# A change to a kernel

A Trainium2 kernel in raw Bass. Each change is traced through the code before it is run; then its result is given, and at the end why.

## The inputs

From the reference program:

~~~python
D_MODEL = 1024
BATCH = 1
SEQ = 256
DEPTH = 1
SSM_EXPAND = 1
D_INNER = SSM_EXPAND * D_MODEL
SSM_HEAD_DIM = 64
SSM_HEADS = D_INNER // SSM_HEAD_DIM
SSM_GROUPS = 4
D_STATE = 128
CONV_K = 4
CONV_DIM = D_INNER + 2 * SSM_GROUPS * D_STATE
SSD_CHUNK = 128
DT_MIN = 1e-3
DT_MAX = 1e-1
NSA_HEAD_DIM = 64
NSA_HEADS = D_MODEL // NSA_HEAD_DIM
NSA_GROUPS = 4
NSA_REP = NSA_HEADS // NSA_GROUPS
NSA_WIDTH = NSA_HEADS * NSA_HEAD_DIM
NSA_KV_WIDTH = NSA_GROUPS * NSA_HEAD_DIM
CMP_BLOCK = 32
CMP_STRIDE = 16
CMP_HIDDEN = 2 * NSA_HEAD_DIM
SEL_BLOCK = 64
SEL_TOPN = 8
WINDOW = 256
Q_BLOCK = 64
N_EXPERTS = 32
TOP_K = 4
D_EXPERT = D_MODEL
SWIGLU_ALPHA = 1.702
SWIGLU_LIMIT = 7.0
NORM_EPS = 1e-5
IN_WIDTHS = (
    D_INNER,
    CONV_DIM,
    SSM_HEADS,
    NSA_WIDTH,
    NSA_KV_WIDTH, NSA_KV_WIDTH,
    NSA_KV_WIDTH, NSA_KV_WIDTH,
    NSA_KV_WIDTH, NSA_KV_WIDTH,
    3 * NSA_HEADS,
    2 * D_MODEL,
)
IN_DIM = int(sum(IN_WIDTHS))
~~~

The reference program's inputs, by name, type and shape:

~~~text
x: float32 [1, 256, 1024]
mix_norm_w: float32 [1, 1024]
w_in: float32 [1, 1024, 7744]
conv_w: float32 [1, 4, 2048]
conv_b: float32 [1, 2048]
dt_bias: float32 [1, 16]
a_log: float32 [1, 16]
d_skip: float32 [1, 16]
ssm_norm_w: float32 [1, 1024]
cmp_pos_k: float32 [1, 32, 64]
cmp_w1_k: float32 [1, 2048, 128]
cmp_w2_k: float32 [1, 128, 64]
cmp_pos_v: float32 [1, 32, 64]
cmp_w1_v: float32 [1, 2048, 128]
cmp_w2_v: float32 [1, 128, 64]
w_branch_ssm: float32 [1, 1024, 1024]
w_branch_nsa: float32 [1, 1024, 1024]
w_out: float32 [1, 1024, 1024]
ffn_norm_w: float32 [1, 1024]
router_w: float32 [1, 1024, 32]
router_b: float32 [1, 32]
w_gate_up: float32 [1, 32, 1024, 2048]
b_gate_up: float32 [1, 32, 2048]
w_down: float32 [1, 32, 1024, 1024]
b_down: float32 [1, 32, 1024]
final_norm_w: float32 [1024]
~~~

## The kernel

This version passes the check below. Parts that the changes do not touch are left out, as marked.

~~~python
from contextlib import ExitStack
import concourse.bass as bass
from concourse import mybir
F32 = mybir.dt.float32
I32 = mybir.dt.int32
U32 = mybir.dt.uint32
F32R = mybir.dt.float32r
ALU = mybir.AluOpType
ACT = mybir.ActivationFunctionType
AX = mybir.AxisListType
P = 128
D = 1024
SEQ = 256
T = SEQ // P
KT = D // P
HEADS = 16
GROUPS = 4
REP = HEADS // GROUPS
DH = 64
CMP_BLOCK, CMP_STRIDE = 32, 16
NCMP = (SEQ - CMP_BLOCK) // CMP_STRIDE + 1
EXPERTS = 32
TOPK = 4
EPS = 1e-5
NEG = -1e30
CAP = 64
RING = 12
STREAM = 4
EXTRA = 4
SPLITS = 3
SLOT = 2048
OFF_Z, OFF_XBC, OFF_DT, OFF_Q = 0, 1024, 3072, 3088
OFF_KC, OFF_VC, OFF_KS, OFF_VS, OFF_KW, OFF_VW = 4112, 4368, 4624, 4880, 5136, 5392
OFF_NG, OFF_MG = 5648, 5696
UNITS = ([("xbc", m) for m in range(8)] + [("small", 0), ("kc", 0), ("vc", 0), ("ks", 0), ("kw", 0),
# ... lines 36 to 38 left out
NU = len(UNITS)
SPLIT_UNITS = [u for u, (kind, _) in enumerate(UNITS) if kind not in ("w1k", "w1v")]
# ... lines 41 to 43 left out
    def unit(kind, m=0):
        out.extend([("H", u[(kind, m)]), ("P", u[(kind, m)])])
# ... lines 46 to 113 left out
TOKENS = token_order()
def hybrid_block(nc, x, mix_norm_w, w_in, conv_w, conv_b, dt_bias, a_log, d_skip, ssm_norm_w,
# ... lines 116 to 118 left out
    with ExitStack() as ctx:
        def sb(name, shape, dt=F32):
            return ctx.enter_context(nc.sbuf_tensor(name, shape, dt))
        def sem(name):
            return ctx.enter_context(nc.semaphore(name))
        def part(t, off, *dims):
            n = 1
            for d in dims:
                n *= d
            names = "abcde"[:len(dims)]
            rank = len(t.shape) - 1
            flat = t[:] if rank == 1 else t[:].rearrange(
                "p " + " ".join("wxyz"[:rank]) + " -> p (" + " ".join("wxyz"[:rank]) + ")")
            v = flat[:, off:off + n]
            if len(dims) == 1:
                return v
            return v.rearrange("p (" + " ".join(names) + ") -> p " + " ".join(names),
                               **{c: d for c, d in zip(names[1:], dims[1:])})
        def at_place(name, shape, place, dt=F32R):
            return nc.alloc_sbuf_tensor_at(name, shape, dt, offset=place)
        ring_at = -(-nc.sbuf_base // 32) * 32
        ring = sb("ring", [P, RING, SLOT])
        X = sb("X", [P, T, D])
        ht_at = -(-nc.sbuf_base // 32) * 32
        HT = sb("HT", [P, KT, SEQ])
        XC = sb("XC", [P, 16, SEQ])
        yv_at = -(-nc.sbuf_base // 32) * 32
        YV = sb("YV", [P, 8, SEQ])
        zs_at = -(-nc.sbuf_base // 32) * 32
        ZS = sb("ZS", [P, 8, SEQ])
        XDT = sb("XDT", [P, 3 * D])
        st_at = -(-nc.sbuf_base // 32) * 32
        ST = sb("ST", [P, D])
        E = sb("E", [P, 2, 512])
        GM = sb("GM", [P, 2, P])
        ec_at = -(-nc.sbuf_base // 32) * 32
        EC = sb("EC", [P, 2, 512])
        CTE = sb("CTE", [P, 2, 512])
        TH = sb("TH", [P, 2, 512])
        QT = sb("QT", [P, 8, SEQ])
        KD = sb("KD", [P, 2, GROUPS, SEQ])
        VT = sb("VT", [P, 2, T, 256])
        PR = sb("PR", [P, P])
        PC = sb("PC", [P, P])
        PH = sb("PH", [P, 96])
        IDN = sb("IDN", [P, P])
        UPP = sb("UPP", [P, P])
        UST = sb("UST", [P, P])
        ONE = sb("ONE", [P, P])
        CM = sb("CM", [P, 256])
        CMC = sb("CMC", [P, T, 16])
        IOI = sb("IOI", [P, P], I32)
        IOT = sb("IOT", [P, P])
        EIO = sb("EIO", [P, EXPERTS])
        TH3 = sb("TH3", [P, 3])
        HM = sb("HM", [P, 8])
        W2K = sb("W2K", [P, 2, DH])
        W2V = sb("W2V", [P, DH])
        DTB = sb("DTB", [P, HEADS])
        ALG = sb("ALG", [P, HEADS])
        DCOL = sb("DCOL", [P, 8])
        RB = sb("RB", [P, EXPERTS])
        SM = sb("SM", [P, T, 64])
        DT = sb("DT", [P, 8, T, HEADS])
        ADT = sb("ADT", [P, T, HEADS])
        CS = sb("CS", [P, T, HEADS])
        DE = sb("DE", [P, HEADS])
        NG = sb("NG", [P, T, 48])
        ss = sb("ss", [P, 8])
        HID = sb("HID", [P, 2, GROUPS, 16])
        BDK = sb("BDK", [P, GROUPS, 2, 16])
        AMX = sb("AMX", [P, 3, 4, 4])
        slot_at = [ring_at + 4 * SLOT * i for i in range(RING)]
        HTL = at_place("HTL", [P, KT, SEQ], slot_at[STREAM])
        OTL = at_place("OTL", [P, KT, SEQ], slot_at[STREAM + 1])
        WH = [at_place(f"WH{i}", [P, SLOT], slot_at[STREAM + 2 + i]) for i in range(SPLITS)]
        WL = [at_place(f"WL{i}", [P, SLOT], slot_at[STREAM + 2 + SPLITS + i]) for i in range(SPLITS)]
        HTH = at_place("HTH", [P, KT, SEQ], ht_at)
        OTH = at_place("OTH", [P, KT, SEQ], zs_at)
        YSH = at_place("YSH", [P, KT, SEQ], ec_at)
        YSL = at_place("YSL", [P, KT, SEQ], yv_at)
        HTHF, HTLF, OTHF, YSHF = [t[:].bitcast(F32) for t in (HTH, HTL, OTH, YSH)]
        WHF = [t[:].bitcast(F32) for t in WH]
        extra = [part(XDT, D, SLOT), at_place("extra1", [P, SLOT], st_at, F32)[:],
                 at_place("extra2", [P, SLOT], ec_at, F32)[:], part(XC, SLOT, SLOT)]
        VBD = part(ST, 0, 2, 8, DH)
        PCS = part(E, 0, T, HEADS, 16)
        PCT = part(E, 512, T, 2, P)
        CSR = part(EC, 512, 512)
        BTK = part(ZS, 0, GROUPS, P)
        HIDT = part(ST, 0, 5, P)
        KCP = EC[:].rearrange("p h (m j) -> p h m j", j=8)
        VCP = CTE[:].rearrange("p h (m j) -> p h m j", j=8)
        CST = part(GM, 0, 6, T, HEADS)
        RW_ = part(GM, 0, KT, EXPERTS)
        HVR = part(CTE, 0, 2, 2, REP, 16)
        KC2 = part(ZS, 0, GROUPS, SEQ)
        VC2 = part(ZS, 1024, GROUPS, SEQ)
        HN = part(ZS, 0, T, D)
        OT = part(ZS, 0, 8, SEQ)
        GA = part(XC, 0, T, 2048)
        SQ = EC
        SP = [part(XDT, 0, 2, 2, 256), part(XDT, 1024, 2, 2, 256), part(TH, 0, 2, 2, 256)]
        PTS = part(XDT, 2048, 2, 512)
        MG = GA[:, :, 0:D]
        H2 = part(XC, 0, T, D)
        H2T = part(XC, 2048, KT, SEQ)
        WFF = part(YV, 0, D)
        WFN = part(YV, 1024, D)
        BGU = part(KD, 0, 2048)
        BDN = part(VT, 0, D)
        XTS = part(ZS, 0, KT, 2, CAP)
        SGA = part(ZS, 1024, 512)
        GBU = part(ZS, 1536, 512)
        LBU = part(HT, 0, 512)
        ABU = part(HT, 512, 512)
        ATS = part(HT, 1024, 4, P)
        YSB = part(HT, 1536, 512)
        CTS = part(QT, 0, 2, T, P)
        SPR = part(QT, 512, T, 2, CAP)
        CPR = part(QT, 768, T, 2, P)
        OHE = part(QT, 1280, 2, CAP)
        C2 = part(QT, 1408, 2, T, 2)
        SLT = part(QT, 1424, T, EXPERTS)
        CW = part(QT, 1488, T, EXPERTS)
        MSK = part(QT, 1552, T, EXPERTS)
        LG = part(QT, 1616, T, EXPERTS)
        MX8 = part(QT, 1680, T, 8)
        CWT = part(QT, 1712, T, P)
        OH4 = part(XDT, 0, T, TOPK, EXPERTS)
        OW4 = part(XDT, 256, T, TOPK, EXPERTS)
        RT = part(XDT, 512, 16, T, 8)
        SQX = part(XC, 2048, T, D)
        RJ = part(ring, 0, T, D)
        IX8 = sb("IX8", [P, T, 8], U32)
        RCI = sb("RCI", [P, 1], I32)
        psum = ctx.enter_context(nc.psum_tensor("psum", [P, 8, 512], F32))
        ring_full = [sem(f"ring_full{i}") for i in range(RING)]
        extra_full = [sem(f"extra_full{i}") for i in range(EXTRA)]
        unit_done = sem("unit_done")
        wh_ready, wl_ready, ys_high, ys_ready, ht_low, mt_low, ot_high = [sem(n) for n in (
            "wh_ready wl_ready ys_high ys_ready ht_low mt_low ot_high").split()]
        proj_free = [sem(f"proj_free{i}") for i in range(3)]
        (x_in, rows_in, small_in, late_in, const_done, dve_own, act_own, pool_own, hn_ready, ht_full,
         ht_act, ht_dve, par_full, par_ready, hv_done, th_ready, th_used, xd_done, sm_ready, dt_e, dt_w,
# ... lines 264 to 283 left out
            "prep_done xte_full xte_ready gu_read ct_full ct_ready y_ready o_full o_read g_ready "
            "sig_ready act_ready at_full at_ready zero_ready").split()]
        loads = {u: 2 if UNITS[u][0] == "small" else 1 for u in range(NU)}
        full_at, slot_total = {}, [0] * RING
        for u in range(NU):
            slot_total[u % STREAM] += 16 * loads[u]
            full_at[u] = slot_total[u % STREAM]
# ... lines 291 to 298 left out
        def slot_view(u, *dims):
            return part(ring, (u % STREAM) * SLOT, *dims)
        def bank(b, *dims, off=0):
            n = 1
            for d in dims:
                n *= d
            v = psum[:, b, off:off + n]
            if len(dims) == 1:
                return v
            names = "abcde"[:len(dims)]
            return v.rearrange("p (" + " ".join(names) + ") -> p " + " ".join(names),
                               **{c: d for c, d in zip(names[1:], dims[1:])})
        at_unit = {x: n for n, x in enumerate(UNITS)}
        def taken(eng, kind, m=0):
            u = at_unit[(kind, m)]
            eng.wait_ge(proj_free[bank_of[u]], freed[u] + 1)
        class Own:
            def __init__(self, eng, s):
                self.eng, self.s, self.n = eng, s, 0
            def mark(self, ins):
                self.n += 1
                ins.then_inc(self.s, 1)
            def settle(self):
                self.eng.wait_ge(self.s, self.n)
        EX2 = EXPERTS // 2
        def rounds(eng):
            eng.wait_ge(round_ready, 1)
            r = eng.value_load(RCI[0:1, 0:1], min_val=1, max_val=4)
            return r
        block = ctx.enter_context(nc.Block())
        @block.sync
        def _(sp):
            sp.dma_start(X[:], x[0].rearrange("(t p) d -> p t d", p=P)).then_inc(x_in, 16)
            def w_cols(w, c0, n):
                return w[0, :, c0:c0 + n].rearrange("(k p) n -> p k n", p=P)
            first = {"z": OFF_Z, "xbc": OFF_XBC, "q": OFF_Q, "kc": OFF_KC, "vc": OFF_VC, "ks": OFF_KS,
                     "vs": OFF_VS, "kw": OFF_KW, "vw": OFF_VW, "mg": OFF_MG}
            for u, (kind, m) in enumerate(UNITS):
# ... lines 337 to 346 left out
                elif kind in ("w1k", "w1v"):
                    w1 = cmp_w1_k if kind == "w1k" else cmp_w1_v
                    sp.dma_start(slot_view(u, 16, P), w1[0].rearrange("(k p) n -> p k n", p=P)).then_inc(full, 16)
                else:
                    w = {"bs": w_branch_ssm, "bn": w_branch_nsa, "wo": w_out}.get(kind, w_in)
                    sp.dma_start(slot_view(u, KT, 256), w_cols(w, first.get(kind, 0) + 256 * m, 256)
                                 ).then_inc(full, 16)
            def load(e, s, j):
                own_slot = s == 1 and j < EXTRA
                dst = extra[j] if own_slot else part(ring, j * SLOT, SLOT)
                if j < 8:
                    src = w_gate_up[0, e, P * j:P * j + P, :].rearrange("(k p) n -> p k n", p=P)
                    dst = dst.rearrange("p (k n) -> p k n", k=1)
                else:
                    src = w_down[0, e, 256 * (j - 8):256 * (j - 8) + 256, :].rearrange("(k p) n -> p k n", p=P)
                    dst = dst.rearrange("p (k n) -> p k n", k=2)
                sp.dma_start(dst, src).then_inc(extra_full[j] if own_slot else ring_full[j], 16)
            for j in range(RING):
                if j < STREAM:
                    last = max(u for u in range(NU) if u % STREAM == j)
                    sp.wait_ge(wl_ready, SPLIT_UNITS.index(last) + 1)
                elif j == STREAM + 1:
                    sp.wait_ge(unit_done, at_unit[("bn", 3)] + 1)
                else:
                    sp.wait_ge(unit_done, NU)
                load(0, 0, j)
            for j in range(RING):
                if j < EXTRA:
                    if j in (0, 1):
                        sp.wait_ge(pv_read, 16)
                    elif j == 2:
                        sp.wait_ge(unit_done, at_unit[("bs", 3)] + 1)
                    else:
                        sp.wait_ge(rt_full, 1)
                else:
                    sp.wait_ge(unit_done, NU + j + 1)
                load(1, 1, j)
            r = rounds(sp)
            with sp.Fori(1, r * EX2) as i:
                for s in range(2):
                    for j in range(RING):
                        if j < EXTRA:
                            sp.wait_ge(unit_done, i * (2 * RING) + (NU + (s - 2) * RING + j + 1))
                        else:
                            sp.wait_ge(unit_done, i * (2 * RING) + (NU + (s - 1) * RING + j + 1))
                        load((i % EX2) * 2 + s, s, j)
            sp.wait_ge(norm_ready, 1)
            sp.dma_start(out[0].rearrange("(t p) d -> p t d", p=P), RJ).then_inc(stored, 16)
            sp.wait_ge(stored, 16)
        @block.gpsimd
        def _(pool):
# ... lines 398 to 440 left out
            for kind, k in TOKENS:
# ... lines 442 to 472 left out
                elif kind == "RW":
                    b, nk = k % 3, P * (k // 8 + 1)
                    pool.wait_ge(w_ready, k + 1)
                    v = SP[b][:, :, :, 0:nk]
                    g.tensor_tensor(v, v, AMX[:, b, 3].rearrange("p (h y) -> p h y", h=2).unsqueeze(3)
                                    .to_broadcast([P, 2, 2, nk]), ALU.mult).then_inc(p_ready, 1)
            pool.wait_ge(slot_ready, 1)
            own.mark(g.memset(YSB, 0.0))
            own.mark(g.memset(CTS[:, 1], 0.0))
            own.settle()
            pool.sem_inc(zero_ready, 1)
        @block.tensor
        def _(pe):
            mm = nc.tensor.matmul
            def tr(o, i):
                return nc.tensor.transpose(o, i, IDN[:, :])
            pe.wait_ge(const_done, 1)
# ... lines 490 to 736 left out
                ins.then_inc(h2t_full, 1)
            pe.wait_ge(h2t_act, 2)
            pe.wait_ge(h2t_dve, 2)
            pe.wait_ge(late_in, 16 * 5)
            for t in range(T):
                for k in range(KT):
                    ins = mm(bank(7, EXPERTS, off=EXPERTS * t), H2T[:, k, P * t:P * t + P], RW_[:, k, :],
                             start=(k == 0), stop=(k == KT - 1))
            ins.then_inc(rt_full, 1)
            pe.wait_ge(msk_ready, 1)
            mm(bank(3, EXPERTS), UST[:], MSK[:, 0], start=True, stop=True)
            mm(bank(3, EXPERTS, off=32), ONE[:], MSK[:, 0], start=True, stop=False)
            mm(bank(3, EXPERTS, off=32), UST[:], MSK[:, 1], start=False, stop=True)
            mm(bank(3, EXPERTS, off=64), ONE[:], MSK[:, 0], start=True, stop=False)
            mm(bank(3, EXPERTS, off=64), ONE[:], MSK[:, 1], start=False, stop=True).then_inc(rk_full, 1)
            for t in range(T):
                ins = tr(bank(4, T, P)[0:EXPERTS, t], CW[:, t])
            ins.then_inc(cwt_full, 1)
            def gather():
                for k in range(KT):
                    for t in range(T):
                        ins = mm(bank(5 + k // 4, P, off=P * (k % 4)), H2[:, t, P * k:P * k + P],
                                 SPR[:, t].rearrange("p a b -> p (a b)"), start=(t == 0), stop=(t == T - 1))
                ins.then_inc(xte_full, 1)
            def combine(n, s):
                pe.wait_ge(o_read, n * 2 + 1)
                for t in range(T):
                    for h in range(2):
                        r = slice(64 * h, 64 * h + 64)
                        ins = mm(psum[:, 3 + 2 * t + h, :], CTS[r, 1 - s, t], YSB[r, :], start=True, stop=True)
                    ins.then_inc(o_full, 1)
            pe.wait_ge(prep_done, 1)
            gather()
            pe.wait_ge(cwt_full, 2)
            for t in range(T):
                if t:
                    pe.wait_ge(acc_ready, t)
                for h in range(2):
                    ins = mm(psum[:, 3 + h, :], CWT[0:EXPERTS, t], BDN[0:EXPERTS, 512 * h:512 * h + 512],
                             start=True, stop=True)
                ins.then_inc(bd_full, 1)
            pe.wait_ge(zero_ready, 1)
            r = rounds(pe)
            with pe.Fori(0, r * EX2) as i:
                for s in range(2):
# ... lines 782 to 787 left out
                        mm(psum[64 * (c % 2):64 * (c % 2) + 64, c // 2, :], OHE[0:EXPERTS, s],
                           BGU[0:EXPERTS, 512 * c:512 * c + 512], start=True, stop=False)
                    for k in range(KT):
                        if k >= EXTRA:
                            w = part(ring, k * SLOT, SLOT)
                            pe.wait_ge(ring_full[k], n * 16 + (slot_total[k] + 16))
                        elif s == 0:
                            w = part(ring, k * SLOT, SLOT)
                            pe.wait_ge(ring_full[k], i * 16 + (slot_total[k] + 16))
                        else:
                            w = extra[k]
                            pe.wait_ge(extra_full[k], i * 16 + 16)
                        for c in range(4):
                            ins = mm(psum[64 * (c % 2):64 * (c % 2) + 64, c // 2, :], XTS[:, k, s],
                                     w[:, 512 * c:512 * c + 512], start=False, stop=(k == KT - 1))
                        ins.then_inc(unit_done, 1)
                    pe.wait_ge(at_ready, n + 1)
                    for t in range(T):
# ... lines 806 to 813 left out
                    ins.then_inc(at_full, 1)
                    pe.wait_ge(at_ready, n + 2)
                    for k in range(KT):
                        slot = 8 + k // 2
                        if s == 1 and k == 4:
                            pe.wait_ge(prep_done, i + 2)
                            pe.wait_ge(o_read, n * 2 + 3)
                            gather()
                        if k % 2 == 0:
                            pe.wait_ge(ring_full[slot], n * 16 + (slot_total[slot] + 16))
                        q, hf = k // 4, (k // 2) % 2
                        lhs = ATS[:, 2 * q + k % 2, 64 * hf:64 * hf + 64]
                        for h in range(2):
                            ins = mm(psum[64 * h:64 * h + 64, 2, :], lhs,
                                     ring[:, slot, 1024 * (k % 2) + 512 * h:1024 * (k % 2) + 512 * h + 512],
                                     start=(k == 0), stop=(k == KT - 1))
                        if k % 2:
                            ins.then_inc(unit_done, 1)
            pe.wait_ge(y_ready, r * EXPERTS + 1)
            pe.wait_ge(ct_ready, r * EXPERTS)
            combine(r * EXPERTS, 0)
        @block.scalar
        def _(act):
# ... lines 837 to 860 left out
            def split(u):
                i = SPLIT_UNITS.index(u)
                act.wait_ge(ring_full[u % STREAM], full_at[u])
                if i >= SPLITS:
                    act.wait_ge(unit_done, SPLIT_UNITS[i - SPLITS] + 1)
                n = KT * (64 if UNITS[u][0] == "small" else 256)
                a(WH[i % SPLITS][:, 0:n], slot_view(u, n), ACT.Copy).then_inc(wh_ready, 1)
# ... lines 868 to 1008 left out
            act.wait_ge(mg_ready, 4)
            act.wait_ge(unit_done, NU - 4)
            act.dma_start(RW_, router_w[0].rearrange("(k p) e -> p k e", p=P)).then_inc(late_in, 16)
            act.dma_start(WFF, ffn_norm_w[0].partition_broadcast(P)).then_inc(late_in, 16)
            act.dma_start(WFN, final_norm_w.partition_broadcast(P)).then_inc(late_in, 16)
            act.dma_start(BGU[0:EXPERTS, :], b_gate_up[0]).then_inc(late_in, 16)
            act.dma_start(BDN[0:EXPERTS, :], b_down[0]).then_inc(late_in, 16)
            act.wait_ge(x2_ready, 4)
            for t in range(T):
                a(SQX[:, t], X[:, t], ACT.Square, accum_out=ss[:, t:t + 1]).then_inc(ss_ready, 1)
# ... lines 1019 to 1029 left out
            def tokens_in():
                for b in range(2):
                    ins = a(XTS[:, 4 * b:4 * b + 4].rearrange("p a b c -> p (a b c)"), psum[:, 5 + b], ACT.Copy)
                ins.then_inc(xte_ready, 1)
            act.wait_ge(xte_full, 1)
            tokens_in()
            act.wait_ge(zero_ready, 1)
            act.sem_inc(y_ready, 1)
            act.sem_inc(at_ready, 1)
            r = rounds(act)
            with act.Fori(0, r * EX2) as i:
                for s in range(2):
# ... lines 1042 to 1046 left out
                    act.wait_ge(at_full, n + 1)
                    a(ATS.rearrange("p a b -> p (a b)"), psum[:, 7], ACT.Copy).then_inc(at_ready, 1)
                    if s == 1:
                        act.wait_ge(xte_full, i + 2)
                        tokens_in()
                    act.wait_ge(unit_done, n * RING + (NU + RING))
                    a(YSB, psum[:, 2], ACT.Copy).then_inc(y_ready, 1)
            act.wait_ge(final_in, 1)
            for t in range(T):
# ... lines 1056 to 1059 left out
        def _(dve):
            own = Own(dve, dve_own)
            v = nc.vector
            def inv_rms(n, done):
                dve.wait_ge(ss_ready, 2 * n)
                done(v.tensor_scalar(ss[:, 0:2], ss[:, 0:2], 1.0 / D, EPS, ALU.mult, ALU.add))
                dve.wait_ge(sq_root, n)
                own.mark(v.reciprocal(ss[:, 4:6], ss[:, 2:4]))
                own.settle()
# ... lines 1069 to 1079 left out
            def split(u):
                i = SPLIT_UNITS.index(u)
                dve.wait_ge(wh_ready, i + 1)
                n = KT * (64 if UNITS[u][0] == "small" else 256)
                v.tensor_tensor(WL[i % SPLITS][:, 0:n], slot_view(u, n), WHF[i % SPLITS][:, 0:n], ALU.subtract
                                ).then_inc(wl_ready, 1)
# ... lines 1086 to 1370 left out
                        dve.wait_ge(pv_full, k)
                    v.tensor_copy(PTS[:, 1, 0:n], psum[:, 6, 0:n]).then_inc(pt_dve, 1)
            inv_rms(2, lambda ins: ins.then_inc(lg_ready, 1))
            dve.wait_ge(late_in, 16 * 5)
            for t in range(T):
                v.scalar_tensor_tensor(out=H2[:, t], in0=X[:, t], scalar=ss[:, 4 + t:5 + t], in1=WFF,
                                       op0=ALU.mult, op1=ALU.mult).then_inc(h2_ready, 1)
# ... lines 1378 to 1391 left out
            own.settle()
            v.tensor_copy(RT[:, 0], IX8[:]).then_inc(mx_ready, 1)
            dve.wait_ge(mx_ready, 1)
            for t in range(T):
                for q in range(TOPK):
                    own.mark(v.tensor_scalar(OH4[:, t, q], EIO[:], RT[:, 0, t, q:q + 1], None, ALU.is_equal))
            own.settle()
            for t in range(T):
                own.mark(v.tensor_reduce(MSK[:, t], OH4[:, t].rearrange("p q e -> p e q"), AX.X, ALU.add))
            dve.wait_ge(te_ready, 1)
            for t in range(T):
                own.mark(v.reciprocal(RT[:, 4, t, 0:1], RT[:, 3, t, 0:1]))
            own.settle()
# ... lines 1405 to 1408 left out
                own.mark(v.tensor_tensor(OW4[:, t], OH4[:, t], RT[:, 5, t, 0:TOPK].unsqueeze(2)
                                         .to_broadcast([P, TOPK, EXPERTS]), ALU.mult))
            own.settle()
            for t in range(T):
                own.mark(v.tensor_reduce(CW[:, t], OW4[:, t].rearrange("p q e -> p e q"), AX.X, ALU.add))
            own.settle()
            dve.sem_inc(msk_ready, 1)
            dve.wait_ge(rk_full, 1)
            own.mark(v.tensor_scalar(MSK, MSK, -1e4, 1e4, ALU.mult, ALU.add))
            own.mark(v.tensor_reduce(RT[:, 6, 0, 0:1], bank(3, EXPERTS, off=64), AX.X, ALU.max))
# ... lines 1419 to 1425 left out
            own.settle()
            dve.sem_inc(round_ready, 1)
            dve.sem_inc(slot_ready, 1)
            dve.wait_ge(cwt_full, 1)
            own.mark(v.tensor_copy(CWT[0:EXPERTS], bank(4, T, P)[0:EXPERTS]))
            own.settle()
            dve.sem_inc(cwt_full, 1)
            def prepare(e0, settled, base):
                cols = bass.ds(e0, 2)
                def go(k, ins):
                    ins.then_inc(dve_own, 1)
                    return ins
                v.tensor_copy(C2[:, 0], SLT[:, :, cols]).then_inc(dve_own, 1)
                v.tensor_copy(C2[:, 1], CW[:, :, cols]).then_inc(dve_own, 1)
                v.tensor_copy(OHE[0:EXPERTS], IDN[0:EXPERTS, cols].unsqueeze(2)
                              .to_broadcast([EXPERTS, 2, CAP])).then_inc(dve_own, 1)
                dve.wait_ge(dve_own, base + 3)
                v.tensor_scalar(SLT[:, :, cols], SLT[:, :, cols], float(-CAP), None, ALU.add).then_inc(dve_own, 1)
                for t in range(T):
                    for s in range(2):
                        v.tensor_scalar(SPR[:, t, s], IOT[:, 0:CAP], C2[:, 0, t, s:s + 1], None, ALU.is_equal
                                        ).then_inc(dve_own, 1)
                        v.tensor_scalar(CPR[:, t, s], IOT[:], C2[:, 0, t, s:s + 1], C2[:, 1, t, s:s + 1],
                                        ALU.is_equal, ALU.mult).then_inc(dve_own, 1)
                dve.wait_ge(dve_own, base + 12)
                dve.sem_inc(prep_done, 1)
            PREP = 12
            prepare(0, None, own.n)
            for t in range(T):
                dve.wait_ge(bd_full, t + 1)
                xo = X[:, t].rearrange("p (a b) -> p a b", a=2)
                v.tensor_tensor(xo, xo, psum[:, 3:5, :], ALU.add).then_inc(acc_ready, 1)
            dve.wait_ge(acc_ready, T)
            base = own.n + PREP
            per = PREP + 2
            dve.sem_inc(gu_read, 1)
            dve.sem_inc(o_read, 1)
            r = rounds(dve)
            with dve.Fori(0, r * EX2) as i:
                for s in range(2):
                    n = i * 2 + s
                    dve.wait_ge(unit_done, n * RING + (NU + 8))
                    gu = psum[:, 0:2, :].rearrange("p q (f two) -> p q f two", two=2)
                    v.tensor_scalar(GBU.rearrange("p (q f) -> p q f", q=2), gu[:, :, :, 0], 7.0, None, ALU.min
                                    ).then_inc(g_ready, 1)
                    v.tensor_scalar(LBU.rearrange("p (q f) -> p q f", q=2), gu[:, :, :, 1], 7.0, -7.0,
                                    ALU.min, ALU.max).then_inc(gu_read, 1)
                    dve.wait_ge(sig_ready, n + 1)
                    v.tensor_tensor(GBU, GBU, SGA, ALU.mult).then_inc(dve_own, 1)
# ... lines 1475 to 1478 left out
                    for t in range(T):
                        dve.wait_ge(o_full, n * 2 + (t + 1))
                        xo = X[:, t].rearrange("p (a b) -> p a b", a=2)
                        v.tensor_tensor(xo, xo, psum[:, 3 + 2 * t:5 + 2 * t, :], ALU.add).then_inc(o_read, 1)
                    if s == 1:
                        dve.wait_ge(ct_full, n + 1)
                        prepare(((i + 1) % EX2) * 2, None, i * per + (base + 2))
            nexp = r * EXPERTS
            for t in range(T):
                dve.wait_ge(o_full, nexp * 2 + (t + 1))
                xo = X[:, t].rearrange("p (a b) -> p a b", a=2)
                v.tensor_tensor(xo, xo, psum[:, 3 + 2 * t:5 + 2 * t, :], ALU.add).then_inc(o_read, 1)
            dve.wait_ge(o_read, nexp * 2 + 3)
            dve.sem_inc(final_in, 1)
# ... lines 1493 to 1502 left out
_INS = ['x', 'mix_norm_w', 'w_in', 'conv_w', 'conv_b', 'dt_bias', 'a_log', 'd_skip', 'ssm_norm_w',
# ... lines 1504 to 1506 left out
def kernel(**inputs):
# ... lines 1508 to 1513 left out
    for name in _INS:
        a = _np.ascontiguousarray(inputs[name])
        arrays[f"in_{name}_dram"] = a
        args.append(nc.dram_tensor(f"in_{name}_dram", a.shape, _mybir.dt.from_np(a.dtype), kind="ExternalInput").ap())
    args.append(nc.dram_tensor("out_0_dram", (1, 256, 1024), _mybir.dt.float32, kind="ExternalOutput").ap())
# ... lines 1519 to 1522 left out
~~~

## The check

Each version is built for the chip and then run in the instruction-level simulator with its race detector on. The run must end, and the outputs must be finite and agree with the reference within bounds. A version can fail by a data race, a semaphore race, a deadlock, NaN or inf, wrong values, a read of memory that it has not written, or a refusal by the build. The simulator fills memory that was never written with NaN and refuses most reads of bytes that still belong to an earlier tile. The race detector takes semaphore waits and drains, with what follows from them, as order. Queue order serves between TensorE's matmuls and transposes, except in the row-tile case below; on another engine it does not order a compute instruction's write after an earlier compute instruction's read, whatever the distance. It also counts as data races, when nothing orders them, two engines on one PSUM bank and 32-partition quadrant, reads included; two matmuls from different row tiles of one tiling mode into one bank and quadrant; and two Pool instructions in which different Q7 cores both read or both write the same 16 partitions, the cores being counted from each operand's start partition. A wait on an engine's compute instruction covers its earlier compute instructions. Most reads of SBUF or PSUM bytes last written under another tensor's name are refused, padding included.

## Change 1, to the kernel above

~~~diff
--- before.py
+++ after.py
@@ -25,8 +25,9 @@
 NEG = -1e30
 CAP = 64
 RING = 12
+UNITS_E = 12
+SLOTS = 17
 STREAM = 4
-EXTRA = 4
 SPLITS = 3
 SLOT = 2048
 OFF_Z, OFF_XBC, OFF_DT, OFF_Q = 0, 1024, 3072, 3088
@@ -154,9 +155,10 @@
         ec_at = -(-nc.sbuf_base // 32) * 32
         EC = sb("EC", [P, 2, 512])
         CTE = sb("CTE", [P, 2, 512])
-        TH = sb("TH", [P, 2, 512])
         QT = sb("QT", [P, 8, SEQ])
         KD = sb("KD", [P, 2, GROUPS, SEQ])
+        th_at = -(-nc.sbuf_base // 32) * 32
+        TH = sb("TH", [P, 2, 512])
         VT = sb("VT", [P, 2, T, 256])
         PR = sb("PR", [P, P])
         PC = sb("PC", [P, P])
@@ -199,8 +201,19 @@
         YSL = at_place("YSL", [P, KT, SEQ], yv_at)
         HTHF, HTLF, OTHF, YSHF = [t[:].bitcast(F32) for t in (HTH, HTL, OTH, YSH)]
         WHF = [t[:].bitcast(F32) for t in WH]
-        extra = [part(XDT, D, SLOT), at_place("extra1", [P, SLOT], st_at, F32)[:],
-                 at_place("extra2", [P, SLOT], ec_at, F32)[:], part(XC, SLOT, SLOT)]
+        rslot = [part(ring, i * SLOT, SLOT) for i in range(RING)]
+        last_split = [(len(SPLIT_UNITS) - 1 - i) % SPLITS for i in range(SPLITS)]
+        places = [rslot[0], rslot[1], rslot[2], rslot[3],
+                  part(XDT, D, SLOT),
+                  at_place("slot5", [P, SLOT], st_at, F32)[:],
+                  at_place("slot6", [P, SLOT], th_at, F32)[:],
+                  at_place("slot7", [P, SLOT], ec_at, F32)[:],
+                  rslot[STREAM + 1]]
+        for i in (2, 1, 0):
+            places += [rslot[STREAM + 2 + last_split[i]], rslot[STREAM + 2 + SPLITS + last_split[i]]]
+        places += [rslot[STREAM], part(XC, SLOT, SLOT)]
+        def slot_of(s, j):
+            return (UNITS_E * s + j) % SLOTS
         VBD = part(ST, 0, 2, 8, DH)
         PCS = part(E, 0, T, HEADS, 16)
         PCT = part(E, 512, T, 2, P)
@@ -226,7 +239,6 @@
         WFF = part(YV, 0, D)
         WFN = part(YV, 1024, D)
         BGU = part(KD, 0, 2048)
-        BDN = part(VT, 0, D)
         XTS = part(ZS, 0, KT, 2, CAP)
         SGA = part(ZS, 1024, 512)
         GBU = part(ZS, 1536, 512)
@@ -240,11 +252,11 @@
         OHE = part(QT, 1280, 2, CAP)
         C2 = part(QT, 1408, 2, T, 2)
         SLT = part(QT, 1424, T, EXPERTS)
-        CW = part(QT, 1488, T, EXPERTS)
-        MSK = part(QT, 1552, T, EXPERTS)
-        LG = part(QT, 1616, T, EXPERTS)
-        MX8 = part(QT, 1680, T, 8)
-        CWT = part(QT, 1712, T, P)
+        CWP = part(QT, 1488, T, 2, CAP)
+        CW = CWP[:, :, 0, 0:EXPERTS]
+        MSK = part(QT, 1744, T, EXPERTS)
+        LG = part(QT, 1808, T, EXPERTS)
+        MX8 = part(QT, 1872, T, 8)
         OH4 = part(XDT, 0, T, TOPK, EXPERTS)
         OW4 = part(XDT, 256, T, TOPK, EXPERTS)
         RT = part(XDT, 512, 16, T, 8)
@@ -253,11 +265,11 @@
         IX8 = sb("IX8", [P, T, 8], U32)
         RCI = sb("RCI", [P, 1], I32)
         psum = ctx.enter_context(nc.psum_tensor("psum", [P, 8, 512], F32))
-        ring_full = [sem(f"ring_full{i}") for i in range(RING)]
-        extra_full = [sem(f"extra_full{i}") for i in range(EXTRA)]
+        ring_full = [sem(f"ring_full{i}") for i in range(STREAM)]
+        slot_full = [sem(f"slot_full{i}") for i in range(SLOTS)]
         unit_done = sem("unit_done")
-        wh_ready, wl_ready, ys_high, ys_ready, ht_low, mt_low, ot_high = [sem(n) for n in (
-            "wh_ready wl_ready ys_high ys_ready ht_low mt_low ot_high").split()]
+        cw_ready, spr_ready, wh_ready, wl_ready, ys_high, ys_ready, ht_low, mt_low, ot_high = [sem(n) for n in (
+            "cw_ready spr_ready wh_ready wl_ready ys_high ys_ready ht_low mt_low ot_high").split()]
         proj_free = [sem(f"proj_free{i}") for i in range(3)]
         (x_in, rows_in, small_in, late_in, const_done, dve_own, act_own, pool_own, hn_ready, ht_full,
          ht_act, ht_dve, par_full, par_ready, hv_done, th_ready, th_used, xd_done, sm_ready, dt_e, dt_w,
@@ -284,7 +296,7 @@
             "prep_done xte_full xte_ready gu_read ct_full ct_ready y_ready o_full o_read g_ready "
             "sig_ready act_ready at_full at_ready zero_ready").split()]
         loads = {u: 2 if UNITS[u][0] == "small" else 1 for u in range(NU)}
-        full_at, slot_total = {}, [0] * RING
+        full_at, slot_total = {}, [0] * STREAM
         for u in range(NU):
             slot_total[u % STREAM] += 16 * loads[u]
             full_at[u] = slot_total[u % STREAM]
@@ -321,6 +333,11 @@
             def settle(self):
                 self.eng.wait_ge(self.s, self.n)
         EX2 = EXPERTS // 2
+        PAIR = 2 * UNITS_E
+        def slot_loads(i, s, j):
+            u = UNITS_E * s + j
+            twice = (u % SLOTS) + SLOTS < PAIR
+            return i * (32 if twice else 16) + (32 if u >= SLOTS else 16)
         def rounds(eng):
             eng.wait_ge(round_ready, 1)
             r = eng.value_load(RCI[0:1, 0:1], min_val=1, max_val=4)
@@ -352,44 +369,44 @@
                     sp.dma_start(slot_view(u, KT, 256), w_cols(w, first.get(kind, 0) + 256 * m, 256)
                                  ).then_inc(full, 16)
             def load(e, s, j):
-                own_slot = s == 1 and j < EXTRA
-                dst = extra[j] if own_slot else part(ring, j * SLOT, SLOT)
+                dst = places[slot_of(s, j)]
                 if j < 8:
                     src = w_gate_up[0, e, P * j:P * j + P, :].rearrange("(k p) n -> p k n", p=P)
                     dst = dst.rearrange("p (k n) -> p k n", k=1)
                 else:
                     src = w_down[0, e, 256 * (j - 8):256 * (j - 8) + 256, :].rearrange("(k p) n -> p k n", p=P)
                     dst = dst.rearrange("p (k n) -> p k n", k=2)
-                sp.dma_start(dst, src).then_inc(extra_full[j] if own_slot else ring_full[j], 16)
-            for j in range(RING):
-                if j < STREAM:
-                    last = max(u for u in range(NU) if u % STREAM == j)
+                sp.dma_start(dst, src).then_inc(slot_full[slot_of(s, j)], 16)
+            for u in range(PAIR):
+                if u < STREAM:
+                    last = max(n for n in range(NU) if n % STREAM == u)
                     sp.wait_ge(wl_ready, SPLIT_UNITS.index(last) + 1)
-                elif j == STREAM + 1:
+                elif u in (4, 5, 6):
+                    sp.wait_ge(pv_read, 16)
+                elif u == 7:
+                    sp.wait_ge(unit_done, at_unit[("bs", 3)] + 1)
+                elif u == 8:
                     sp.wait_ge(unit_done, at_unit[("bn", 3)] + 1)
+                elif u < 15:
+                    sp.wait_ge(unit_done, NU - (14 - u) // 2)
+                elif u == 15:
+                    sp.wait_ge(unit_done, NU)
+                elif u == 16:
+                    sp.wait_ge(rt_full, 1)
                 else:
-                    sp.wait_ge(unit_done, NU)
-                load(0, 0, j)
-            for j in range(RING):
-                if j < EXTRA:
-                    if j in (0, 1):
-                        sp.wait_ge(pv_read, 16)
-                    elif j == 2:
-                        sp.wait_ge(unit_done, at_unit[("bs", 3)] + 1)
-                    else:
-                        sp.wait_ge(rt_full, 1)
-                else:
-                    sp.wait_ge(unit_done, NU + j + 1)
-                load(1, 1, j)
+                    sp.wait_ge(unit_done, NU + u - SLOTS + 1)
+                load(u // UNITS_E, u // UNITS_E, u % UNITS_E)
             r = rounds(sp)
             with sp.Fori(1, r * EX2) as i:
-                for s in range(2):
-                    for j in range(RING):
-                        if j < EXTRA:
-                            sp.wait_ge(unit_done, i * (2 * RING) + (NU + (s - 2) * RING + j + 1))
-                        else:
-                            sp.wait_ge(unit_done, i * (2 * RING) + (NU + (s - 1) * RING + j + 1))
-                        load((i % EX2) * 2 + s, s, j)
+                for u in range(PAIR):
+                    if u >= SLOTS:
+                        former = u - SLOTS
+                    elif u + SLOTS < PAIR:
+                        former = u + SLOTS - PAIR
+                    else:
+                        former = u - PAIR
+                    sp.wait_ge(unit_done, i * PAIR + (NU + former + 1))
+                    load((i % EX2) * 2 + u // UNITS_E, u // UNITS_E, u % UNITS_E)
             sp.wait_ge(norm_ready, 1)
             sp.dma_start(out[0].rearrange("(t p) d -> p t d", p=P), RJ).then_inc(stored, 16)
             sp.wait_ge(stored, 16)
@@ -476,9 +493,11 @@
                     v = SP[b][:, :, :, 0:nk]
                     g.tensor_tensor(v, v, AMX[:, b, 3].rearrange("p (h y) -> p h y", h=2).unsqueeze(3)
                                     .to_broadcast([P, 2, 2, nk]), ALU.mult).then_inc(p_ready, 1)
-            pool.wait_ge(slot_ready, 1)
-            own.mark(g.memset(YSB, 0.0))
-            own.mark(g.memset(CTS[:, 1], 0.0))
+            pool.wait_ge(unit_done, NU)
+            for r in (32, 96):
+                own.mark(g.memset(YSB[r:r + 32], 0.0))
+                own.settle()
+            own.mark(g.memset(CWP, 0.0))
             own.settle()
             pool.sem_inc(zero_ready, 1)
         @block.tensor
@@ -737,7 +756,7 @@
                 ins.then_inc(h2t_full, 1)
             pe.wait_ge(h2t_act, 2)
             pe.wait_ge(h2t_dve, 2)
-            pe.wait_ge(late_in, 16 * 5)
+            pe.wait_ge(late_in, 16 * 6)
             for t in range(T):
                 for k in range(KT):
                     ins = mm(bank(7, EXPERTS, off=EXPERTS * t), H2T[:, k, P * t:P * t + P], RW_[:, k, :],
@@ -749,8 +768,9 @@
             mm(bank(3, EXPERTS, off=32), UST[:], MSK[:, 1], start=False, stop=True)
             mm(bank(3, EXPERTS, off=64), ONE[:], MSK[:, 0], start=True, stop=False)
             mm(bank(3, EXPERTS, off=64), ONE[:], MSK[:, 1], start=False, stop=True).then_inc(rk_full, 1)
-            for t in range(T):
-                ins = tr(bank(4, T, P)[0:EXPERTS, t], CW[:, t])
+            pe.wait_ge(cw_ready, 1)
+            for t in range(T):
+                ins = tr(bank(4, T, P)[:, t], CWP[:, t].rearrange("p a b -> p (a b)"))
             ins.then_inc(cwt_full, 1)
             def gather():
                 for k in range(KT):
@@ -765,17 +785,8 @@
                         r = slice(64 * h, 64 * h + 64)
                         ins = mm(psum[:, 3 + 2 * t + h, :], CTS[r, 1 - s, t], YSB[r, :], start=True, stop=True)
                     ins.then_inc(o_full, 1)
-            pe.wait_ge(prep_done, 1)
+            pe.wait_ge(spr_ready, 1)
             gather()
-            pe.wait_ge(cwt_full, 2)
-            for t in range(T):
-                if t:
-                    pe.wait_ge(acc_ready, t)
-                for h in range(2):
-                    ins = mm(psum[:, 3 + h, :], CWT[0:EXPERTS, t], BDN[0:EXPERTS, 512 * h:512 * h + 512],
-                             start=True, stop=True)
-                ins.then_inc(bd_full, 1)
-            pe.wait_ge(zero_ready, 1)
             r = rounds(pe)
             with pe.Fori(0, r * EX2) as i:
                 for s in range(2):
@@ -788,15 +799,8 @@
                         mm(psum[64 * (c % 2):64 * (c % 2) + 64, c // 2, :], OHE[0:EXPERTS, s],
                            BGU[0:EXPERTS, 512 * c:512 * c + 512], start=True, stop=False)
                     for k in range(KT):
-                        if k >= EXTRA:
-                            w = part(ring, k * SLOT, SLOT)
-                            pe.wait_ge(ring_full[k], n * 16 + (slot_total[k] + 16))
-                        elif s == 0:
-                            w = part(ring, k * SLOT, SLOT)
-                            pe.wait_ge(ring_full[k], i * 16 + (slot_total[k] + 16))
-                        else:
-                            w = extra[k]
-                            pe.wait_ge(extra_full[k], i * 16 + 16)
+                        w = places[slot_of(s, k)]
+                        pe.wait_ge(slot_full[slot_of(s, k)], slot_loads(i, s, k))
                         for c in range(4):
                             ins = mm(psum[64 * (c % 2):64 * (c % 2) + 64, c // 2, :], XTS[:, k, s],
                                      w[:, 512 * c:512 * c + 512], start=False, stop=(k == KT - 1))
@@ -814,18 +818,18 @@
                     ins.then_inc(at_full, 1)
                     pe.wait_ge(at_ready, n + 2)
                     for k in range(KT):
-                        slot = 8 + k // 2
+                        w = places[slot_of(s, 8 + k // 2)]
                         if s == 1 and k == 4:
                             pe.wait_ge(prep_done, i + 2)
                             pe.wait_ge(o_read, n * 2 + 3)
                             gather()
                         if k % 2 == 0:
-                            pe.wait_ge(ring_full[slot], n * 16 + (slot_total[slot] + 16))
+                            pe.wait_ge(slot_full[slot_of(s, 8 + k // 2)], slot_loads(i, s, 8 + k // 2))
                         q, hf = k // 4, (k // 2) % 2
                         lhs = ATS[:, 2 * q + k % 2, 64 * hf:64 * hf + 64]
                         for h in range(2):
                             ins = mm(psum[64 * h:64 * h + 64, 2, :], lhs,
-                                     ring[:, slot, 1024 * (k % 2) + 512 * h:1024 * (k % 2) + 512 * h + 512],
+                                     w[:, 1024 * (k % 2) + 512 * h:1024 * (k % 2) + 512 * h + 512],
                                      start=(k == 0), stop=(k == KT - 1))
                         if k % 2:
                             ins.then_inc(unit_done, 1)
@@ -1012,7 +1016,10 @@
             act.dma_start(WFF, ffn_norm_w[0].partition_broadcast(P)).then_inc(late_in, 16)
             act.dma_start(WFN, final_norm_w.partition_broadcast(P)).then_inc(late_in, 16)
             act.dma_start(BGU[0:EXPERTS, :], b_gate_up[0]).then_inc(late_in, 16)
-            act.dma_start(BDN[0:EXPERTS, :], b_down[0]).then_inc(late_in, 16)
+            act.wait_ge(unit_done, NU)
+            for h in range(2):
+                act.dma_start(YSB[64 * h:64 * h + EXPERTS], b_down[0][:, 512 * h:512 * h + 512]
+                              ).then_inc(late_in, 16)
             act.wait_ge(x2_ready, 4)
             for t in range(T):
                 a(SQX[:, t], X[:, t], ACT.Square, accum_out=ss[:, t:t + 1]).then_inc(ss_ready, 1)
@@ -1031,9 +1038,13 @@
                 for b in range(2):
                     ins = a(XTS[:, 4 * b:4 * b + 4].rearrange("p a b c -> p (a b c)"), psum[:, 5 + b], ACT.Copy)
                 ins.then_inc(xte_ready, 1)
+            act.wait_ge(cwt_full, 1)
+            own.mark(a(CTS[:, 1], bank(4, T, P), ACT.Copy))
             act.wait_ge(xte_full, 1)
             tokens_in()
+            own.settle()
             act.wait_ge(zero_ready, 1)
+            act.wait_ge(late_in, 16 * 6)
             act.sem_inc(y_ready, 1)
             act.sem_inc(at_ready, 1)
             r = rounds(act)
@@ -1049,7 +1060,7 @@
                     if s == 1:
                         act.wait_ge(xte_full, i + 2)
                         tokens_in()
-                    act.wait_ge(unit_done, n * RING + (NU + RING))
+                    act.wait_ge(unit_done, n * UNITS_E + (NU + UNITS_E))
                     a(YSB, psum[:, 2], ACT.Copy).then_inc(y_ready, 1)
             act.wait_ge(final_in, 1)
             for t in range(T):
@@ -1371,7 +1382,7 @@
                         dve.wait_ge(pv_full, k)
                     v.tensor_copy(PTS[:, 1, 0:n], psum[:, 6, 0:n]).then_inc(pt_dve, 1)
             inv_rms(2, lambda ins: ins.then_inc(lg_ready, 1))
-            dve.wait_ge(late_in, 16 * 5)
+            dve.wait_ge(late_in, 16 * 6)
             for t in range(T):
                 v.scalar_tensor_tensor(out=H2[:, t], in0=X[:, t], scalar=ss[:, 4 + t:5 + t], in1=WFF,
                                        op0=ALU.mult, op1=ALU.mult).then_inc(h2_ready, 1)
@@ -1393,11 +1404,14 @@
             v.tensor_copy(RT[:, 0], IX8[:]).then_inc(mx_ready, 1)
             dve.wait_ge(mx_ready, 1)
             for t in range(T):
-                for q in range(TOPK):
-                    own.mark(v.tensor_scalar(OH4[:, t, q], EIO[:], RT[:, 0, t, q:q + 1], None, ALU.is_equal))
+                own.mark(v.tensor_tensor(OH4[:, t], EIO[:].unsqueeze(1).to_broadcast([P, TOPK, EXPERTS]),
+                                         RT[:, 0, t, 0:TOPK].unsqueeze(2).to_broadcast([P, TOPK, EXPERTS]),
+                                         ALU.is_equal))
             own.settle()
             for t in range(T):
                 own.mark(v.tensor_reduce(MSK[:, t], OH4[:, t].rearrange("p q e -> p e q"), AX.X, ALU.add))
+            own.settle()
+            dve.sem_inc(msk_ready, 1)
             dve.wait_ge(te_ready, 1)
             for t in range(T):
                 own.mark(v.reciprocal(RT[:, 4, t, 0:1], RT[:, 3, t, 0:1]))
@@ -1409,10 +1423,13 @@
                 own.mark(v.tensor_tensor(OW4[:, t], OH4[:, t], RT[:, 5, t, 0:TOPK].unsqueeze(2)
                                          .to_broadcast([P, TOPK, EXPERTS]), ALU.mult))
             own.settle()
-            for t in range(T):
-                own.mark(v.tensor_reduce(CW[:, t], OW4[:, t].rearrange("p q e -> p e q"), AX.X, ALU.add))
-            own.settle()
-            dve.sem_inc(msk_ready, 1)
+            dve.wait_ge(zero_ready, 1)
+            for t in range(T):
+                for h in range(2):
+                    own.mark(v.tensor_reduce(CWP[:, t, h, 0:EXPERTS], OW4[:, t].rearrange("p q e -> p e q"),
+                                             AX.X, ALU.add))
+            own.settle()
+            dve.sem_inc(cw_ready, 1)
             dve.wait_ge(rk_full, 1)
             own.mark(v.tensor_scalar(MSK, MSK, -1e4, 1e4, ALU.mult, ALU.add))
             own.mark(v.tensor_reduce(RT[:, 6, 0, 0:1], bank(3, EXPERTS, off=64), AX.X, ALU.max))
@@ -1426,15 +1443,8 @@
             own.settle()
             dve.sem_inc(round_ready, 1)
             dve.sem_inc(slot_ready, 1)
-            dve.wait_ge(cwt_full, 1)
-            own.mark(v.tensor_copy(CWT[0:EXPERTS], bank(4, T, P)[0:EXPERTS]))
-            own.settle()
-            dve.sem_inc(cwt_full, 1)
-            def prepare(e0, settled, base):
+            def prepare(e0, base, first=False):
                 cols = bass.ds(e0, 2)
-                def go(k, ins):
-                    ins.then_inc(dve_own, 1)
-                    return ins
                 v.tensor_copy(C2[:, 0], SLT[:, :, cols]).then_inc(dve_own, 1)
                 v.tensor_copy(C2[:, 1], CW[:, :, cols]).then_inc(dve_own, 1)
                 v.tensor_copy(OHE[0:EXPERTS], IDN[0:EXPERTS, cols].unsqueeze(2)
@@ -1445,17 +1455,17 @@
                     for s in range(2):
                         v.tensor_scalar(SPR[:, t, s], IOT[:, 0:CAP], C2[:, 0, t, s:s + 1], None, ALU.is_equal
                                         ).then_inc(dve_own, 1)
+                if first:
+                    dve.wait_ge(dve_own, base + 8)
+                    dve.sem_inc(spr_ready, 1)
+                for t in range(T):
+                    for s in range(2):
                         v.tensor_scalar(CPR[:, t, s], IOT[:], C2[:, 0, t, s:s + 1], C2[:, 1, t, s:s + 1],
                                         ALU.is_equal, ALU.mult).then_inc(dve_own, 1)
                 dve.wait_ge(dve_own, base + 12)
                 dve.sem_inc(prep_done, 1)
             PREP = 12
-            prepare(0, None, own.n)
-            for t in range(T):
-                dve.wait_ge(bd_full, t + 1)
-                xo = X[:, t].rearrange("p (a b) -> p a b", a=2)
-                v.tensor_tensor(xo, xo, psum[:, 3:5, :], ALU.add).then_inc(acc_ready, 1)
-            dve.wait_ge(acc_ready, T)
+            prepare(0, own.n, first=True)
             base = own.n + PREP
             per = PREP + 2
             dve.sem_inc(gu_read, 1)
@@ -1464,7 +1474,7 @@
             with dve.Fori(0, r * EX2) as i:
                 for s in range(2):
                     n = i * 2 + s
-                    dve.wait_ge(unit_done, n * RING + (NU + 8))
+                    dve.wait_ge(unit_done, n * UNITS_E + (NU + 8))
                     gu = psum[:, 0:2, :].rearrange("p q (f two) -> p q f two", two=2)
                     v.tensor_scalar(GBU.rearrange("p (q f) -> p q f", q=2), gu[:, :, :, 0], 7.0, None, ALU.min
                                     ).then_inc(g_ready, 1)
@@ -1482,7 +1492,7 @@
                         v.tensor_tensor(xo, xo, psum[:, 3 + 2 * t:5 + 2 * t, :], ALU.add).then_inc(o_read, 1)
                     if s == 1:
                         dve.wait_ge(ct_full, n + 1)
-                        prepare(((i + 1) % EX2) * 2, None, i * per + (base + 2))
+                        prepare(((i + 1) % EX2) * 2, i * per + (base + 2))
             nexp = r * EXPERTS
             for t in range(T):
                 dve.wait_ge(o_full, nexp * 2 + (t + 1))
~~~

### Trace

1. Hunks in order.
 - Constants: `UNITS_E = 12`, `SLOTS = 17`; `EXTRA` goes.
 - SBUF order: `TH` moves to just before `VT`, with `th_at`.
 - `places` holds 17 weight slots; `slot_of(s, j)` indexes them.
 - `BDN` and `CWT` go. `CWP` is at QT 1488; `MSK`, `LG`, `MX8` shift; `CW` becomes a view of `CWP`.
 - Semaphores: `ring_full` shrinks to 4; `slot_full` (17), `cw_ready` and `spr_ready` are new.
 - `slot_loads`, the SP prologue and the SP loop are rewritten.
 - Pool zeroes part of `YSB` and all of `CWP`.
 - PE: `late_in` 96, full 128-row transposes into bank 4, gather on `spr_ready`, bias matmuls removed.
 - ACT: `b_down` goes into `YSB`, and bank 4 into `CTS[:, 1]`.
 - DVE: broadcast `OH4`, earlier `msk_ready`, doubled `CW`, `prepare` reordered, bias add removed.

2. Geometry. `places` has 4 + 5 + 6 + 2 = 17 entries. `slot5` covers ST (1024) + E (1024). `slot7` covers EC + CTE, and YSH there is still 8·256 = 2048 words. `slot6` covers TH (1024) + VT (2·2·256 = 1024), adjacent after the move, all multiples of 32 bytes. No new storage is declared, so the total stands. In QT, CWP is 1488..1744, MSK to 1808, LG to 1872, MX8 to 1888, below 2048 and disjoint from SLT (1424..1488). Each slot is written and read through the same view, so no name mismatch arises.

3. Slot schedule. Pair units u = 0..23 use slot u % 17, so slots 0..6 serve twice. In the SP loop at i = 1, u = 0: `former = 0 + 17 - 24 = -7`, wait NU + 24 - 6 = NU + 18, meaning units 0..17 are done; u = 17 was the last user of slot 0. At u = 7: `former = -17`, wait NU + 8, unit 7 of pair 0 is done. At u = 16: NU + 17, correct. At u = 17: `former = 0`, NU + 25, unit 0 of pair 1, correct. PE increments `unit_done` 8 + 4 times per expert in that order, so the counts match for middle and last pairs too.

4. `slot_loads`: slot 0, pair 0, u = 0 gives 16; u = 17 gives 32; pair 1 gives 48 and 64. Slot 7 gives 16, 32. Can two loads of a slot fill one count together? The second is issued only after `unit_done` of the first's reader, which follows PE's wait. Each semaphore thus has one DMA in flight. Loads total r·16 pairs, and PE consumes the same number, so slot 0 is idle when RJ is written.

5. Prologue reuse. u = 0..3 wait on the last `wl_ready` of their stream slot, as formerly. u = 4, 5 keep `pv_read` 16, u = 7 keeps bs 3, u = 8 keeps bn 3. u = 9, 10 wait NU - 2 for `last_split[2]`, the third-last split; u = 11, 12 wait NU - 1; u = 13, 14 wait NU. Unit NU - 3 done means `unit_done` NU - 2, and ACT's own reuse rule (`SPLIT_UNITS[i - SPLITS] + 1`) shows that this count frees WH and WL. u = 15 (HTL) waits NU. u = 16 (XC upper, holding H2T) waits `rt_full`. u = 17..23 wait NU + 1..NU + 7, the readers of u = 0..6.
 For u = 6: are TH and VT free at `pv_read` 16? SP[2] is in TH; k = 14 is its last index, while k = 15 uses SP[0]. PTS, in XDT, feeds the PV matmuls, and the old slot at XDT 1024..3072 depended on the same count. VT appears to be the other PV operand, though those lines are left out. With BDN gone, no printed later access of VT remains. Later scratch use of TH cannot be excluded from printed lines.

6. `YSB` initialisation. Pool writes rows 32..63 and 96..127; ACT DMAs rows 0..31 and 64..95, each [32, 512]. All rows are covered under HT. Both wait `unit_done >= NU`, after the last matmul reading the HT place. Pool's memsets are settled individually. `CWP` zeroing also follows NU, after PE's reads of QT. `late_in` now counts RW, WFF, WFN, BGU and two halves: 6·16 = 96, and every printed wait uses that full total.

7. CW path. DVE settles MSK and signals, waits `zero_ready`, then writes CWP[t, h, 0:32] four times and settles before `cw_ready`. Is there a cycle? Pool waits only on NU after its tokens; PE finishes rank matmuls on `msk_ready`, then waits `cw_ready`; DVE waits `rk_full` afterwards. It closes. The transposes are 128×128 with IDN. Rows 0..31 and 64..95 carry CW, the rest zero.
 ACT copies bank 4 to CTS[:, 1] after `cwt_full`, settles, then waits `zero_ready` and `late_in` before raising `y_ready`. ACT may read PSUM and write fp32 SBUF, so the operands are legal.

8. First combine: n = 0, s = 0 reads `CTS[r, 1, t]` and `YSB[r, :]`, giving the sum of CW·b_down for column half h in bank 3 + 2t + h. That equals the removed bias, added once through the ordinary X add. Later rounds do not repeat it, since n = 0 occurs once.
 Bank 4 is rewritten by combine: the printed tail pairs it with `y_ready`, and the loop's corresponding wait lies in omitted lines. DVE's bank 3 reads precede `o_read`.

9. Removed waits on PE: `prep_done` 1, `cwt_full` 2, `acc_ready`, `zero_ready`. First gather needs SPR: three copies, one SLT add and four SPR writes make base + 8, then `spr_ready`; correct. OHE is covered too. Is CPR covered before the first transposes? DVE raises `gu_read` and `o_read` only after base + 12; `combine(0, 0)` visibly waits `o_read` 1. PE's matching `gu_read` wait before overwriting banks 0 and 1 must be in omitted lines 782 to 787, where the first gate matmuls start. `zero_ready` reaches PE through `y_ready`. Bank 4 and `cwt_full` 2 have no remaining PE consumer of CWT.

10. DVE arithmetic. OH4[:, t] is [P, 4, 32], with both inputs broadcast to that shape and starting at partition 0. `prepare` totals 12 increments as before, so `base + 2` and `per` 14 remain valid. SLT is changed only after its copy is awaited at base + 3. CPR reads C2, which was settled at the same wait.

11. Semaphores rise by 7: from 12 + 4 to 4 + 17, plus 2. The unprinted total cannot be formed, but the increase is small. The Trainium skill gives 256 per core.

12. Weighing: no printed line leads to a failure. The riskiest new access is the early load into `slot6` over TH and VT, closed by `sp.wait_ge(pv_read, 16)` as far as printed lines show. Next is the first CPR transpose, closed by `dve.sem_inc(gu_read, 1)` after `base + 12` if PE waits there. The forecast is a pass, with residual doubt in omitted lines.

Verdict before the run: it passes the check (chance of passing: 80 in 100).

### Result

The version passed the check.

## Why change 1 passed

A near version failed with a data race:

~~~text
RaceCondition: Serialization hazard (Pool instruction with Q7 core 0 writing SBUF partitions 32-47 then Pool instruction with Q7 core 2 writing SBUF partitions 32-47): the earlier instruction is Pool instruction #68 and engine Pool is only synchronized with Pool instructions through #67 when the current instruction issues; two Q7 cores both reading, or both writing, the same 16 SBUF partitions at the same time can corrupt data and hang the Pool engine (seen on trn2 hardware). Make the Pool engine wait for the earlier instruction's completion before it issues the current one.
Earlier instruction:
[cut]
~~~

From that version to this one:

~~~diff
--- before.py
+++ after.py
@@ -497,4 +497,5 @@
             for r in (32, 96):
                 own.mark(g.memset(YSB[r:r + 32], 0.0))
+                own.settle()
             own.mark(g.memset(CWP, 0.0))
             own.settle()
~~~

The place where it could most easily have broken is Pool's three memsets in a row: `YSB[32:64]`, `YSB[96:128]`, then all 128 partitions of `CWP`. The rule comes from the message and the check: two Pool instructions must not let different Q7 cores write the same 16 partitions unordered. Cores are counted from each operand's start partition. So in the first memset core 0 writes 32-47 and core 1 writes 48-63; in the `CWP` memset core 2 writes 32-47 and core 3 writes 48-63. The second memset's cores 0 and 1 likewise meet cores 6 and 7 of `CWP` at 96-127. That the bytes differ (`YSB` in HT, `CWP` in QT) does not matter.

`own.settle()` inside the loop makes Pool wait for each memset before `CWP` issues. The near version lacks only that line. Its message has core 0 of Pool instruction #68 and then core 2 of a later one writing 32-47; these are likely the `YSB[32:64]` and `CWP` memsets, and Pool was synchronized only through #67. The Trainium skill's GPSIMD page agrees that consecutive Pool instructions are no barrier between the cores.

On a chip. No chip run of this version is shown, and a pass in the simulator leaves that open.

The trace in hindsight. Step 6 came nearest: "Pool's memsets are settled individually" names the deciding line, but without the reason. The overlap of core 0 with core 2 at partitions 32-47 is never worked out, and step 12 ranks `slot6` riskiest instead. The waits recount to NU + 18, NU + 8, NU + 17 and NU + 25, `late_in` to 96, `spr_ready` to base + 8 and the semaphore rise to 7.

Step 5 rested on left-out lines for the PV operands and the tail of UNITS; step 8 for the loop's `y_ready` wait; step 9 for the `gu_read` wait and for `zero_ready` reaching PE through `y_ready`. The pass settles, in the simulator, the doubts over `slot6`, bank 4 and CPR.

To carry over. When Pool memsets on partial partition ranges are added beside a full-range one, count the Q7 cores from each operand's start partition and check that Pool waits between any two in which different cores write the same 16 partitions, even if the bytes are disjoint.
